# A change to a kernel

A Trainium2 kernel in Tile for eight cores. Each change is traced through the code before it is run; then its result is given, and at the end why.

## The inputs

From the reference program:

~~~python
D_MODEL = 2048
BATCH = 1
SEQ = 256
DEPTH = 1
D_MIX = D_MODEL
HEAD_DIM = 128
D_MLSTM = D_MIX // 2
D_FOX = D_MIX // 4
D_CONV = D_MIX - D_MLSTM - D_FOX
MLSTM_HEADS = D_MLSTM // HEAD_DIM
FOX_HEADS = D_FOX // HEAD_DIM
MLSTM_CONV_WIDTH = 4
CONV_WIDTH = 31
D_FF = 4 * D_MODEL
MLSTM_CHUNK = 128
FOX_Q_BLOCK = 128
EPS = 1e-6
IN_SPLITS = (D_MLSTM, D_MLSTM, D_MLSTM, D_MLSTM, MLSTM_HEADS, MLSTM_HEADS,
             D_FOX, D_FOX, D_FOX, FOX_HEADS, D_CONV, D_CONV)
D_IN = 4 * D_MLSTM + 2 * MLSTM_HEADS + 3 * D_FOX + FOX_HEADS + 2 * D_CONV
MLSTM_F_OFF = 4 * D_MLSTM + MLSTM_HEADS
FOX_F_OFF = 4 * D_MLSTM + 2 * MLSTM_HEADS + 3 * D_FOX
kernel_name = "hybrid_mlstm_fox_conformer_trunk"
_first_inputs = setup_float32
_narrow_inputs = setup_float32
~~~

The reference program's inputs, by name, type and shape, before any split over the cores:

~~~text
x: bfloat16 [1, 256, 2048]
norm_mix: bfloat16 [1, 2048]
w_in: bfloat16 [1, 2048, 6676]
b_in: bfloat16 [1, 6676]
mlstm_conv_w: bfloat16 [1, 4, 2048]
mlstm_conv_b: bfloat16 [1, 2048]
mlstm_head_norm: bfloat16 [1, 8, 128]
fox_head_norm: bfloat16 [1, 4, 128]
conv_dw_w: bfloat16 [1, 31, 512]
conv_dw_b: bfloat16 [1, 512]
conv_ln_g: bfloat16 [1, 512]
conv_ln_b: bfloat16 [1, 512]
w_out: bfloat16 [1, 2048, 2048]
norm_ffn: bfloat16 [1, 2048]
w_up: bfloat16 [1, 2048, 8192]
w_down: bfloat16 [1, 8192, 2048]
final_norm: bfloat16 [2048]
~~~

## The kernel

This version passes the check below.

~~~python
import contextlib
import math
import concourse.bass as bass
from concourse import mybir
BF = mybir.dt.bfloat16
F32 = mybir.dt.float32
AF = mybir.ActivationFunctionType
OP = mybir.AluOpType
AX = mybir.AxisListType
A3 = ("core_a", "core_b", "hbm")
G8 = [list(range(8))]
EPS = 1e-6
SCALE = 128 ** -0.5
def input_shard_spec():
    return {
        "w_out": (None, None, A3),
        "w_up": (None, None, A3),
        "w_down": (None, A3, None),
        "conv_dw_w": (None, None, A3),
        "conv_dw_b": (None, A3),
        "mlstm_head_norm": (None, A3, None),
        "fox_head_norm": (None, ("core_a", "core_b"), None),
    }
def kernel(tc, ins, outs):
    nc = tc.nc
    out = outs[0]
    V, S, T, P, Y = nc.vector, nc.scalar, nc.tensor, nc.gpsimd, nc.sync
    w_in = ins["w_in"][0].rearrange("(k p) n -> p k n", p=128)
    b_in = ins["b_in"]
    def after(a, b):
        tc.add_manual_dep(a.ins, b.ins.name,
                          mybir.DependencyInfo(mybir.DependencyClass.Sync, mybir.DependencyReason.DATA), reason="order")
    with contextlib.ExitStack() as st:
        st.enter_context(tc.manual_schedule())
        sb = st.enter_context(tc.sbuf_pool(name="sb", bufs=1))
        wk = st.enter_context(tc.sbuf_pool(name="wk", bufs=2))
        psp = st.enter_context(tc.psum_pool(name="psp", bufs=7))
        psd = st.enter_context(tc.psum_pool(name="psd", bufs=1))
        def ps(shape=(128, 512), dt=F32):
            return psp.tile(list(shape), dt, name="ps", tag="ps")
        def tl(shape, dt, name, tag=None):
            return sb.tile(list(shape), dt, name=name, **({"tag": tag} if tag else {}))
        pida = S.partition_id()
        ones = tl([128, 256], BF, "ones")
        V.memset(ones[:], 1.0)
        pwm = psd.tile([128, 512], F32, name="pwm")
        def warm(n):
            for _ in range(n):
                T.matmul(pwm[:, 0:256], lhsT=ones[:, 0:128], rhs=ones[:], start=True, stop=True)
        warm(15)
        onesf = tl([128, 256], F32, "onesf")
        P.memset(onesf[:], 1.0)
        identf = tl([128, 128], F32, "identf")
        P.affine_select(out=identf[:], in_=onesf[:, 0:128], pattern=[[1, 128]], compare_op=OP.is_equal, fill=0.0,
                        base=0, channel_multiplier=-1)
        ident = tl([128, 128], BF, "ident")
        V.tensor_copy(ident[:], identf[:])
        prm = tl([32, 128], BF, "prm")
        x = tl([128, 2, 2048], BF, "x", "tx")
        xs = ins["x"][0].rearrange("(t p) d -> p t d", p=128)
        P.dma_start(out=prm[0:16, :], in_=ins["norm_mix"].rearrange("a (k p) -> (a k) p", p=128))
        P.dma_start(out=prm[16:32, :], in_=ins["norm_ffn"].rearrange("a (k p) -> (a k) p", p=128))
        pidp = P.partition_id()
        prm2 = tl([51, 128], BF, "prm2")
        V.memset(prm2[:], 0.0)
        br = tl([1, 1236], BF, "br")
        BM, BFX, BU, BMC, BCB, BG = 0, 512, 768, 896, 1152, 1216
        mc = ins["mlstm_conv_w"][0]
        cw = ins["conv_dw_w"][0]
        gfin = tl([128, 256], BF, "gfin")
        smalls = [
            (br[:, BG:BG + 16], b_in[:, 4096:4112]),
            (br[:, BG + 16:BG + 20], b_in[:, 5648:5652]),
            (br[:, BM:BM + 512], b_in[:, bass.ds(pidp * 512, 512)]),
            (prm2[1:32, 0:64], cw),
            (prm2[0:31, 64:128], cw),
            (br[:, BU:BU + 128].rearrange("o (g n) -> o g n", g=2),
             b_in[:, 5652:6676].rearrange("o (g n) -> o g n", g=2)[:, :, bass.ds(pidp * 64, 64)]),
            (prm2[32:33, :].rearrange("o (g n) -> o g n", g=2), ins["conv_dw_b"][:, :].unsqueeze(1).to_broadcast([1, 2, 64])),
            (prm2[33:37, :], mc[:, bass.ds(pidp * 128, 128)]),
            (prm2[37:41, :], mc[:, bass.ds(pidp * 128 + 1024, 128)]),
            (br[:, BMC:BMC + 256].rearrange("o (g n) -> o g n", g=2),
             ins["mlstm_conv_b"].rearrange("o (g n) -> o g n", g=2)[:, :, bass.ds(pidp * 128, 128)]),
            (prm2[41:42, :], ins["mlstm_head_norm"][0]),
            (prm2[42:43, :], ins["fox_head_norm"][0]),
        ] + [(prm2[r0:r0 + 4, :].rearrange("q (r p) -> q r p", r=8), ins[nm].rearrange("o (r q p) -> (o q) r p", r=8, q=4))
             for (r0, nm) in ((43, "conv_ln_g"), (47, "conv_ln_b"))] + [
            (br[:, BFX:BFX + 256], b_in[:, bass.ds(pidp * 256 + 4112, 256)]),
        ]
        smalls.sort(key=lambda p: p[0].tensor.name.startswith("br"))
        wM = tl([128, 16, 512], BF, "wM", "twM")
        wG = tl([128, 16, 20], BF, "wG")
        wC = tl([128, 16, 128], BF, "wC")
        wF = tl([128, 16, 256], BF, "wF", "twF")
        wO = tl([128, 16, 256], BF, "wO")
        wU = tl([128, 16, 1024], BF, "wU")
        wDn = tl([128, 8, 2048], BF, "wDn")
        wo = ins["w_out"][0]
        wu = ins["w_up"][0].rearrange("(k p) n -> p k n", p=128)
        wd = ins["w_down"][0].rearrange("(k p) n -> p k n", p=128)
        bulk = []
        def big(out_, in_, q=Y, depth=4):
            bulk.append(q.dma_start(out=out_, in_=in_))
            if len(bulk) > depth:
                after(bulk[-1], bulk[-1 - depth])
        def xload(hh):
            for t in range(2):
                Y.dma_start(out=x[:, t, hh * 1024:(hh + 1) * 1024], in_=xs[:, t, hh * 1024:(hh + 1) * 1024])
        xload(0)
        big(wM[:, 0:2, :], w_in[:, 0:2, bass.ds(pida * 512, 512)], q=S)
        S.preload_act_table_set("natural_log_exp_and_others")
        xload(1)
        pid = Y.partition_id()
        for i in range(1, 8):
            big(wM[:, 2 * i:2 * i + 2, :], w_in[:, 2 * i:2 * i + 2, bass.ds(pid * 512, 512)])
        big(wG[:, :, 0:16], w_in[:, :, 4096:4112])
        big(wG[:, :, 16:20], w_in[:, :, 5648:5652])
        for i in range(2):
            big(wC[:, 8 * i:8 * i + 8, 0:64], w_in[:, 8 * i:8 * i + 8, bass.ds(pid * 64 + 5652, 64)])
            big(wC[:, 8 * i:8 * i + 8, 64:128], w_in[:, 8 * i:8 * i + 8, bass.ds(pid * 64 + 6164, 64)])
        for i in range(4):
            big(wF[:, 4 * i:4 * i + 4, :], w_in[:, 4 * i:4 * i + 4, bass.ds(pid * 256 + 4112, 256)])
        for i in range(3):
            big(wO[:, 4 * i:4 * i + 4, :], wo[512 * i:512 * i + 512, :].rearrange("(k p) n -> p k n", p=128))
        woc = wo[1536:2048, :].rearrange("(r q p) n -> r p q n", r=8, q=4)
        for r in range(8):
            Y.dma_start(out=wO[16 * r:16 * r + 16, 12:16, :], in_=woc[r])
        def loadU(hf, ks, gate=None):
            for i in ks:
                big(wU[:, 2 * i:2 * i + 2, hf * 512:(hf + 1) * 512], wu[:, 2 * i:2 * i + 2, hf * 512:(hf + 1) * 512])
                if gate is not None and i == ks[0]:
                    after(bulk[-1], gate)
        loadU(0, range(4))
        fn = ins["final_norm"].rearrange("(c n) -> c n", c=8)
        for a in range(16):
            Y.dma_start(out=gfin[8 * a:8 * a + 8, :], in_=fn)
        for o, i in smalls:
            P.dma_start(out=o, in_=i)
        epsc = tl([128, 1], F32, "epsc")
        V.memset(epsc[:], EPS)
        lneps = tl([128, 1], F32, "lneps")
        V.memset(lneps[:], math.log(EPS))
        msrc = tl([128, 8, 260], BF, "msrc")
        fsrc = tl([128, 8, 256], BF, "fsrc")
        mflat = msrc[:].rearrange("p r n -> p (r n)")
        fflat = fsrc[:].rearrange("p r n -> p (r n)")
        V.memset(mflat.bitcast(F32), 0.0)
        V.memset(fflat.bitcast(F32), 0.0)
        yb = tl([128, 144], BF, "yb")
        V.memset(yb[:].bitcast(F32), 0.0)
        o128 = tl([128, 128], BF, "o128")
        V.memset(o128[:], 1.0 / 128)
        m512 = tl([128, 128], BF, "m512")
        V.memset(m512[:], 1.0 / 512)
        trib = tl([128, 256], BF, "trib")
        P.affine_select(out=trib[:], in_=ones[:], pattern=[[1, 256]], compare_op=OP.is_ge, fill=0.0,
                        base=0, channel_multiplier=-1)
        zerof = tl([128, 384], F32, "zerof")
        P.memset(zerof[:], 0.0)
        MK = tl([128, 384], F32, "MK")
        P.affine_select(out=MK[:, 0:256], in_=zerof[:, 0:256], pattern=[[1, 256]], compare_op=OP.is_ge, fill=1e30,
                        base=0, channel_multiplier=-1)
        P.affine_select(out=MK[:, 256:384], in_=zerof[:, 0:128], pattern=[[1, 128]], compare_op=OP.is_ge, fill=1e30,
                        base=0, channel_multiplier=-1)
        MF = tl([128, 384], F32, "MF")
        P.affine_select(out=MF[:], in_=zerof[:], pattern=[[-1, 384]], compare_op=OP.is_ge, fill=-1e30,
                        base=128, channel_multiplier=1)
        kp = tl([128, 135], mybir.dt.int32, "kp")
        P.iota(kp[:], pattern=[[0, 135]], base=0, channel_multiplier=1)
        jp = tl([128, 135], mybir.dt.int32, "jp")
        P.iota(jp[:], pattern=[[1, 135]], base=0, channel_multiplier=0)
        mdst = tl([128, 8, 260], BF, "mdst")
        fdst = tl([128, 8, 256], BF, "fdst")
        ycs = tl([128, 2, 4, 16], BF, "ycs")
        ycg = tl([128, 4, 256], BF, "ycg")
        yag = tl([128, 8, 128], BF, "yag")
        ymg = tl([128, 8, 256], BF, "ymg")
        x2g = tl([128, 8, 2, 256], BF, "x2g")
        s2g = tl([128, 8, 2], F32, "s2g")
        xq = tl([128, 16, 16], BF, "xq")
        mdf = mdst[:].rearrange("p r n -> p (r n)")
        ff = fdst[:].rearrange("p r n -> p (r n)")
        rsd = [mflat[:, 0:2048], fflat]
        fgt = [mdf[:, 0:2048].rearrange("p (r n) -> p r n", r=8), fdst[:]]
        shared = [msrc, fsrc, mdst, fdst, ycs, ycg, yag, ymg, x2g, s2g, xq]
        cc = st.enter_context(tc.collective(replica_groups=G8, shared_outs=[s[:] for s in shared], sems=16))
        sem = iter(cc.sems)
        def trig(dst, src, s=None, **kw):
            s = next(sem) if s is None else s
            n = cc.remote_dma_broadcast_einops(dst, src, remote_sem=s, **kw)
            return s, n, dst
        def recv(h):
            cc.wait_inc(h[0], h[1], acquire=[h[2]])
        def xchg(dst, src, **kw):
            recv(trig(dst, src, **kw))
        pt = ps([128, 32], BF)
        T.transpose(pt[:], prm[:], ident[0:32, 0:32])
        pc = tl([128, 32], F32, "pc")
        V.tensor_copy(pc[:], pt[:])
        hT = tl([128, 16, 256], BF, "hT", "thT")
        ss = tl([128, 4], F32, "ss")
        scr = tl([128, 1024], BF, "scr", "scr")
        scr2 = tl([128, 1024], BF, "scr2", "scr2")
        def squares(h):
            S.activation(scr[:], x[:, 0, h * 1024:(h + 1) * 1024], AF.Square, accum_out=ss[:, h * 2:h * 2 + 1])
            V.scalar_tensor_tensor(out=scr2[:], in0=x[:, 1, h * 1024:(h + 1) * 1024], scalar=1.0,
                                   in1=x[:, 1, h * 1024:(h + 1) * 1024],
                                   op0=OP.mult, op1=OP.mult, accum_out=ss[:, h * 2 + 1:h * 2 + 2])
        def xpose(kk):
            pp = ps([128, 2, 256])
            for t in range(2):
                for j in range(2):
                    k = 2 * kk + j
                    T.matmul(pp[:, j, t * 128:(t + 1) * 128], lhsT=x[:, t, k * 128:(k + 1) * 128], rhs=ident[:],
                             start=True, stop=True)
            for j in range(2):
                k = 2 * kk + j
                if kk % 2 == 0:
                    V.tensor_scalar(hT[:, k, :], pp[:, j, :], pc[:, k:k + 1], None, OP.mult)
                else:
                    S.activation(hT[:, k, :], pp[:, j, :], AF.Copy, scale=pc[:, k:k + 1])
        pM = [ps() for _ in range(2)]
        def projM(k):
            for j in range(4):
                T.matmul(pM[j // 2][:, (j % 2) * 256:(j % 2) * 256 + 256], lhsT=wM[:, k, j * 128:(j + 1) * 128],
                         rhs=hT[:, k, :], start=(k == 0 and j % 2 == 0), stop=False)
        for kk in range(4):
            xpose(kk)
        projM(0)
        projM(1)
        xpose(4)
        xpose(5)
        projM(2)
        projM(3)
        xpose(6)
        xpose(7)
        squares(0)
        squares(1)
        ms = tl([128, 2], F32, "ms")
        V.tensor_tensor(out=ms[:], in0=ss[:, 0:2], in1=ss[:, 2:4], op=OP.add)
        rs = tl([128, 4], F32, "rs")
        S.activation(ms[:], ms[:], AF.Ln, scale=1.0 / 2048, bias=epsc[:])
        S.activation(rs[:, 0:2], ms[:], AF.Exp, scale=-0.5)
        sqb = tl([128, 2], BF, "sqb")
        S.activation(sqb[:], ms[:], AF.Exp, scale=0.5)
        pidv = V.partition_id()
        pidt = T.partition_id()
        for k in range(4, 16):
            projM(k)
            if k == 8:
                pt2 = ps([128, 51], BF)
                T.transpose(pt2[:], prm2[:], ident[0:51, 0:51])
                pc2 = tl([128, 51], F32, "pc2")
                V.tensor_copy(pc2[:], pt2[:])
                hpc = tl([128, 51], F32, "hpc")
                V.tensor_scalar(hpc[:], pc2[:], 0.5, None, OP.mult)
                I2 = tl([128, 64], F32, "I2")
                V.tensor_add(I2[:], identf[:, 0:64], identf[:, 64:128])
                hbr = tl([1, 256], BF, "hbr")
                V.tensor_scalar(hbr[:], br[:, BMC:BMC + 256], 0.5, None, OP.mult)
                pbg = ps([128, 20])
                T.matmul(pbg[:], lhsT=ones[0:1, 0:128], rhs=br[:, BG:BG + 20], start=True, stop=True)
                bgf = tl([128, 20], F32, "bgf")
                V.tensor_copy(bgf[:], pbg[:])
                mdiag = tl([128, 8, 128], BF, "mdiag")
                cdiag = tl([128, 16, 2, 64], BF, "cdiag")
                for o in range(2):
                    P.tensor_tensor(out=cdiag[:, :, o, :], in0=I2[:].unsqueeze(1).to_broadcast([128, 16, 64]),
                                    in1=hpc[:, 0:32].rearrange("p (m o) -> p m o", o=2)[:, :, 1 - o:2 - o].to_broadcast([128, 16, 64]),
                                    op=OP.mult)
                V.tensor_tensor(out=mdiag[:], in0=identf[:].unsqueeze(1).to_broadcast([128, 8, 128]),
                                in1=hpc[:, 33:41].unsqueeze(2).to_broadcast([128, 8, 128]), op=OP.mult)
            if k == 12:
                pr_ = ps()
                for t in range(2):
                    T.matmul(pr_[:, t * 128:(t + 1) * 128], lhsT=rs[:, t:t + 1].to_broadcast([128, 128]), rhs=identf[:],
                             start=True, stop=True)
                    T.matmul(pr_[0:1, 256 + t * 128:256 + (t + 1) * 128], lhsT=sqb[:, t:t + 1], rhs=ident[:],
                             start=True, stop=True)
                R = tl([128, 256], F32, "R")
                S.activation(R[:], pr_[:, 0:256], AF.Copy)
                srow = tl([1, 256], BF, "srow")
                V.tensor_copy(srow[:], pr_[0:1, 256:512])
        for j in range(4):
            T.matmul(pM[j // 2][:, (j % 2) * 256:(j % 2) * 256 + 256], lhsT=br[:, BM + j * 128:BM + (j + 1) * 128],
                     rhs=srow[:], start=False, stop=(j % 2 == 1))
        for i in range(2):
            V.tensor_tensor(out=msrc[:, bass.ds((pidv % 2) * 4 + 2 * i, 2), 4:260], in0=pM[i][:].rearrange("p (j n) -> p j n", j=2),
                            in1=R[:].unsqueeze(1).to_broadcast([128, 2, 256]), op=OP.mult)
        xown = tl([128, 2, 256], BF, "xown")
        gown = tl([128, 2], F32, "gown")
        V.tensor_copy(gown[:], pc[:, bass.ds(pidv * 2 + 16, 2)])
        xchg(mdst[:], msrc[:], rearrange="R p S f -> S p R f")
        pG = ps([128, 2, 20])
        for t in range(2):
            for k in range(16):
                T.matmul(pG[:, t, :], lhsT=hT[:, k, t * 128:(t + 1) * 128], rhs=wG[:, k, :], start=(k == 0), stop=(k == 15))
        gf = tl([128, 2, 3], F32, "gf")
        for t in range(2):
            V.scalar_tensor_tensor(out=gf[:, t, 0:2], in0=pG[:, t, 0:16].rearrange("p (g h) -> p g h", g=2)[:, :, bass.ds(pidv, 1)].rearrange("p g o -> p (g o)"),
                                   scalar=rs[:, t:t + 1],
                                   in1=bgf[:, 0:16].rearrange("p (g h) -> p g h", g=2)[:, :, bass.ds(pidv, 1)].rearrange("p g o -> p (g o)"),
                                   op0=OP.mult, op1=OP.add)
            V.scalar_tensor_tensor(out=gf[:, t, 2:3], in0=pG[:, t, bass.ds(pidv // 2 + 16, 1)], scalar=rs[:, t:t + 1],
                                   in1=bgf[:, bass.ds(pidv // 2 + 16, 1)], op0=OP.mult, op1=OP.add)
        ag = tl([128, 2, 2], F32, "ag")
        mn = tl([128, 2, 2], F32, "mn")
        V.tensor_scalar(mn[:], gf[:, :, 1:3], 0.0, None, OP.min)
        V.scalar_tensor_tensor(out=ag[:], in0=mn[:], scalar=2.0, in1=gf[:, :, 1:3], op0=OP.mult, op1=OP.subtract)
        S.activation(ag[:], ag[:], AF.Exp)
        S.activation(ag[:], ag[:], AF.Ln, bias=1.0)
        S.preload_act_table_set("exp_and_others")
        V.tensor_copy(xown[:], x[:, :, bass.ds(pidv * 256, 256)])
        nL = tl([128, 2, 2], F32, "nL")
        nh = tl([128, 2, 2, 3], BF, "nh")
        V.tensor_tensor(out=nL[:], in0=ag[:], in1=mn[:], op=OP.subtract)
        V.tensor_copy(nh[:, 0, :, 1:3], nL[:])
        V.tensor_copy(nh[:, 0, :, 0:1], gf[:, :, 0:1])
        V.tensor_tensor(out=nh[:, 1, :, 1:3], in0=nL[:], in1=nh[:, 0, :, 1:3], op=OP.subtract)
        V.tensor_tensor(out=nh[:, 1, :, 0:1], in0=gf[:, :, 0:1], in1=nh[:, 0, :, 0:1], op=OP.subtract)
        pug = ps()
        for k in range(16):
            T.matmul(pug[:, 0:256], lhsT=wC[:, k, :], rhs=hT[:, k, :], start=(k == 0), stop=False)
        T.matmul(pug[:, 0:256], lhsT=br[:, BU:BU + 128], rhs=srow[:], start=False, stop=True)
        ug = tl([128, 256], F32, "ug")
        V.tensor_tensor(out=ug[:], in0=pug[:, 0:256], in1=R[:], op=OP.mult)
        eg = tl([64, 256], F32, "eg")
        S.activation(eg[:], ug[64:128, :], AF.Tanh, scale=0.5)
        eg2 = eg[:].rearrange("p (n b) -> p b n", b=2)
        ug2 = ug[0:64, :].rearrange("p (n b) -> p b n", b=2)
        for o in range(2):
            V.scalar_tensor_tensor(out=yb[64 * o:64 * o + 64, 15:143], in0=eg2[:, o, :], scalar=1.0, in1=ug2[:, o, :],
                                   op0=OP.add, op1=OP.mult)
        pB = ps()
        nb = lambda e, t, j: nh[:, e, t, j:j + 1].to_broadcast([128, 128])
        def cums(dst, j, first, last):
            for e in range(2):
                T.matmul(dst[:, 0:256], lhsT=nb(e, 0, j), rhs=trib[:], start=(first and e == 0), stop=False)
                T.matmul(dst[:, 128:256], lhsT=nb(e, 1, j), rhs=trib[:, 0:128], start=False, stop=(last and e == 1))
        cums(pB[:, 256:512], 1, True, False)
        for e in range(2):
            for t in range(2):
                T.matmul(pB[:, 256 + t * 128:384 + t * 128], lhsT=nb(e, t, 0), rhs=ident[:], start=False, stop=False)
        cums(pB[:, 0:256], 1, False, True)
        pac = ps()
        for e in range(2):
            T.matmul(pac[:, 0:1], lhsT=trib[:, 0:128], rhs=nh[:, e, 0, 1:2], start=(e == 0), stop=False)
            T.matmul(pac[:, 1:2], lhsT=trib[:, 128:256], rhs=nh[:, e, 0, 1:2], start=False, stop=False)
            T.matmul(pac[:, 1:2], lhsT=trib[:, 0:128], rhs=nh[:, e, 1, 1:2], start=False, stop=False)
        cums(pac[:, 256:512], 2, False, True)
        acol = tl([128, 2], F32, "acol")
        V.tensor_tensor(out=acol[:], in0=pac[:, 0:2], in1=gf[:, :, 0:1].rearrange("p t o -> p (t o)"), op=OP.add)
        M = tl([128, 256], F32, "M")
        V.tensor_tensor_scan(out=M[:], data0=pB[:, 256:512], data1=zerof[:, 0:256], initial=0.0, op0=OP.max, op1=OP.max)
        D = tl([128, 384], F32, "D")
        V.scalar_tensor_tensor(out=D[:, 0:256], in0=M[:], scalar=acol[:, 0:1], in1=MK[:, 0:256], op0=OP.subtract, op1=OP.max)
        V.scalar_tensor_tensor(out=D[:, 256:384], in0=M[:, 128:256], scalar=acol[:, 1:2], in1=MK[:, 256:384],
                               op0=OP.subtract, op1=OP.max)
        pF = ps()
        for k in range(8):
            for j in range(2):
                T.matmul(pF[:, j * 256:(j + 1) * 256], lhsT=wF[:, k, j * 128:(j + 1) * 128], rhs=hT[:, k, :],
                         start=(k == 0 and j == 0), stop=False)
        mo = pidt // 4
        ma = pida // 4
        S.activation(D[:], D[:], AF.Exp, scale=-1.0)
        emt = tl([128, 256], F32, "emt")
        V.tensor_tensor(out=emt[:], in0=pB[:, 0:256], in1=M[:], op=OP.subtract)
        V.tensor_scalar(emt[:], emt[:], 27.0, None, OP.min)
        S.activation(emt[:], emt[:], AF.Exp, scale=2.0, bias=lneps[:])
        comb = tl([128, 256], F32, "comb")
        V.tensor_tensor(out=comb[:], in0=pac[:, 256:512], in1=MF[:, bass.ds((1 - pidv % 2) * 128, 256)], op=OP.add)
        pcc = ps()
        for m in range(16):
            T.matmul(pcc[:, 0:128], lhsT=cdiag[:, m, :, :].rearrange("p o c -> p (o c)"), rhs=yb[:, m:m + 128],
                     start=(m == 0), stop=(m == 15))
        ycl = tl([128, 128], BF, "ycl")
        S.activation(ycl[:], pcc[:, 0:128], AF.Identity, bias=pc2[:, 32:33])
        xchg(ycs[:].rearrange("p b q n -> p (b q) n"), ycl[:], rearrange="R (g p) (S n) -> S (R p) g n", sizes={"g": 8, "n": 16})
        pvt = ps([128, 256], BF)
        for t in range(2):
            T.transpose(pvt[:, t * 128:(t + 1) * 128], mdf[:, bass.ds(mo * 260 + 4 * 260 + 4 + t * 128, 128)], ident[:])
        vsb = tl([128, 2, 128], BF, "vsb")
        S.activation(vsb[:].rearrange("p t n -> p (t n)"), pvt[:], AF.Copy)
        og = tl([128, 256], F32, "og")
        S.activation(og[:], mdf[:, bass.ds(ma * 260 + 6 * 260 + 4, 256)], AF.Tanh, scale=0.5)
        V.tensor_scalar(og[:], og[:], 1.0, hpc[:, 41:42], OP.add, OP.mult)
        for k in range(8, 16):
            if k == 15:
                pm = ps()
                for q in range(4):
                    T.matmul(pm[:, 0:32], lhsT=m512[:], rhs=ycs[:, :, q, :], start=(q == 0), stop=(q == 3))
                xc = tl([128, 2, 4, 16], F32, "xc")
                V.tensor_tensor(out=xc[:], in0=ycs[:], in1=pm[:, 0:32].rearrange("p (b n) -> p b n", b=2).unsqueeze(2).to_broadcast([128, 2, 4, 16]), op=OP.subtract)
                sqc = tl([128, 2, 4, 16], BF, "sqc")
                S.activation(sqc[:], xc[:], AF.Square)
                P.tensor_tensor(out=xc[:], in0=xc[:], in1=pc2[:, 43:47].unsqueeze(1).unsqueeze(3).to_broadcast([128, 2, 4, 16]), op=OP.mult)
            for j in range(2):
                T.matmul(pF[:, j * 256:(j + 1) * 256], lhsT=wF[:, k, j * 128:(j + 1) * 128], rhs=hT[:, k, :],
                         start=(k == 0 and j == 0), stop=False)
        for j in range(2):
            T.matmul(pF[:, j * 256:(j + 1) * 256], lhsT=br[:, BFX + j * 128:BFX + (j + 1) * 128], rhs=srow[:],
                     start=False, stop=(j == 1))
        f4 = fsrc[:, bass.ds((pidv % 2) * 4, 4), :].rearrange("p (j d) f -> p j d f", d=2)
        for j in range(2):
            V.tensor_tensor(out=f4[:, j, 0, :], in0=pF[:, j * 256:(j + 1) * 256], in1=R[:], op=OP.mult)
        fe = V.tensor_copy(f4[:, :, 1, :], f4[:, :, 0, :])
        loadU(0, range(4, 8), fe)
        xchg(fdst[:], fsrc[:], rearrange="R p S f -> S p R f")
        pcv = [ps(), ps()]
        tqk = tl([128, 512], F32, "tqk")
        qks = tl([128, 512], BF, "qks")
        for j in range(2):
            for w in range(4):
                T.matmul(pcv[j][:, 0:256], lhsT=mdiag[:, j * 4 + w, :],
                         rhs=mdf[:, bass.ds(mo * 260 + 520 * j + 1 + w, 256)], start=(w == 0), stop=False)
            T.matmul(pcv[j][:, 0:256], lhsT=hbr[:, j * 128:(j + 1) * 128], rhs=ones[0:1, :],
                     start=False, stop=True)
            S.activation(tqk[:, j * 256:(j + 1) * 256], pcv[j][:, 0:256], AF.Tanh)
        pv = ps()
        for q in range(4):
            T.matmul(pv[:, 0:32], lhsT=m512[:], rhs=sqc[:, :, q, :], start=(q == 0), stop=(q == 3))
        V.scalar_tensor_tensor(out=qks[:, 0:256], in0=tqk[:, 0:256], scalar=1.0, in1=pcv[0][:, 0:256], op0=OP.add, op1=OP.mult)
        S.preload_act_table_set("natural_log_exp_and_others")
        rc = tl([128, 32], F32, "rc")
        S.activation(rc[:], pv[:, 0:32], AF.Ln, bias=epsc[:])
        S.activation(rc[:], rc[:], AF.Exp, scale=-0.5)
        V.scalar_tensor_tensor(out=qks[:, 256:512], in0=tqk[:, 256:512], scalar=1.0, in1=pcv[1][:, 0:256], op0=OP.add, op1=OP.mult)
        warm(3)
        pS = ps()
        T.matmul(pS[:, 0:256], lhsT=qks[:, 256:384], rhs=qks[:, 0:256], start=True, stop=True)
        T.matmul(pS[:, 256:384], lhsT=qks[:, 384:512], rhs=qks[:, 128:256], start=True, stop=True)
        warm(3)
        pw = tl([128, 384], BF, "pw")
        V.scalar_tensor_tensor(out=pw[:], in0=pS[:, 0:384], scalar=SCALE, in1=D[:], op0=OP.mult, op1=OP.mult)
        V.tensor_tensor(out=xc[:], in0=xc[:], in1=rc[:].rearrange("p (b n) -> p b n", b=2).unsqueeze(2).to_broadcast([128, 2, 4, 16]), op=OP.mult)
        pn = ps()
        T.matmul(pn[:, 0:256], lhsT=vsb[:, 0, :], rhs=pw[:, 0:256], start=True, stop=False)
        T.matmul(pn[:, 128:256], lhsT=vsb[:, 1, :], rhs=pw[:, 256:384], start=False, stop=True)
        pL = ps()
        T.matmul(pL[:, 0:256], lhsT=ff[:, bass.ds(mo * 256 + (pidt % 2) * 128, 128)], rhs=ff[:, bass.ds(mo * 256 + 512, 256)],
                 start=True, stop=True)
        L = tl([128, 256], F32, "L")
        V.scalar_tensor_tensor(out=L[:], in0=pL[:, 0:256], scalar=-SCALE, in1=comb[:], op0=OP.mult, op1=OP.subtract)
        V.tensor_tensor(out=xc[:], in0=xc[:], in1=pc2[:, 47:51].unsqueeze(1).unsqueeze(3).to_broadcast([128, 2, 4, 16]), op=OP.add)
        V.tensor_scalar(xc[:], xc[:], -44.0, None, OP.max)
        mx = tl([128, 1], F32, "mx")
        V.tensor_reduce(out=mx[:], in_=L[:], op=OP.min, axis=AX.X)
        pdn = ps()
        T.matmul(pdn[:, 0:256], lhsT=ones[:, 0:128], rhs=pw[:, 0:256], start=True, stop=False)
        T.matmul(pdn[:, 128:256], lhsT=ones[:, 0:128], rhs=pw[:, 256:384], start=False, stop=True)
        pvf = ps([128, 256], BF)
        for t in range(2):
            T.transpose(pvf[:, t * 128:(t + 1) * 128], ff[:, bass.ds(mo * 256 + 1024 + t * 128, 128)], ident[:])
        sqm = tl([128, 256], BF, "sqm")
        S.activation(sqm[:], pn[:, 0:256], AF.Square)
        dm = tl([128, 256], F32, "dm")
        S.activation(dm[:], pdn[:, 0:256], AF.Square, scale=EPS ** 0.5)
        va = tl([128, 2, 128], BF, "va")
        S.activation(va[:].rearrange("p t n -> p (t n)"), pvf[:], AF.Copy)
        ec = tl([128, 2, 4, 16], F32, "ec")
        S.activation(ec[:], xc[:], AF.Exp, scale=-1.0)
        pr = tl([128, 256], BF, "pr")
        S.activation(pr[:], L[:], AF.Exp, bias=mx[:], scale=-1.0)
        S.activation(ec[:], ec[:], AF.Ln, bias=1.0)
        S.activation(ec[:], ec[:], AF.Exp, scale=-1.0)
        yc = tl([128, 4, 32], BF, "yc")
        P.tensor_tensor(out=yc[:].rearrange("p q (n b) -> p b q n", b=2), in0=ec[:], in1=xc[:], op=OP.mult)
        xC = trig(ycg[:].rearrange("p q (r t) -> p q r t", r=8), yc[:], repeat="R p q t -> S p q R t")
        pq = ps()
        T.matmul(pq[:, 0:256], lhsT=o128[:], rhs=sqm[:], start=True, stop=True)
        warm(4)
        V.tensor_tensor(out=dm[:], in0=dm[:], in1=emt[:], op=OP.max)
        rm = tl([128, 256], F32, "rm")
        V.tensor_tensor(out=rm[:], in0=pq[:, 0:256], in1=dm[:], op=OP.add)
        pT = ps([128, 256], BF)
        for t in range(2):
            T.transpose(pT[:, t * 128:(t + 1) * 128], pr[:, t * 128:(t + 1) * 128], ident[:])
        warm(2)
        prT = tl([128, 256], BF, "prT")
        V.tensor_copy(prT[:], pT[:])
        V.tensor_tensor(out=og[:], in0=pn[:, 0:256], in1=og[:], op=OP.mult)
        S.activation(rm[:], rm[:], AF.Ln)
        S.activation(rm[:], rm[:], AF.Exp, scale=-0.5)
        pO = ps()
        for t in range(2):
            T.matmul(pO[:, 0:128], lhsT=va[:, t, :], rhs=prT[:, t * 128:(t + 1) * 128], start=(t == 0), stop=False)
        for t in range(2):
            T.matmul(pO[:, 128:256], lhsT=ones[:, 0:128], rhs=prT[:, t * 128:(t + 1) * 128], start=False, stop=(t == 1))
        warm(2)
        yml = tl([128, 256], BF, "yml")
        V.tensor_tensor(out=yml[:], in0=og[:], in1=rm[:], op=OP.mult)
        xM = trig(ymg[:], yml[:], repeat="R p f -> S p R f")
        sqa = tl([128, 128], BF, "sqa")
        S.activation(sqa[:], pO[:, 0:128], AF.Square)
        es = tl([1, 128], BF, "es")
        S.activation(es[:], pO[0:1, 128:256], AF.Square, scale=EPS ** 0.5)
        pOg = tl([128, 128], F32, "pOg")
        V.tensor_scalar(pOg[:], pO[:, 0:128], pc2[:, 42:43], None, OP.mult)
        pOs = ps()
        T.matmul(pOs[:, 0:128], lhsT=o128[:], rhs=sqa[:], start=True, stop=False)
        T.matmul(pOs[:, 0:128], lhsT=ones[0:1, 0:128], rhs=es[:], start=False, stop=True)
        ra = tl([128, 128], F32, "ra")
        S.activation(ra[:], pOs[:, 0:128], AF.Ln)
        S.activation(ra[:], ra[:], AF.Exp, scale=-0.5)
        yal = tl([128, 128], BF, "yal")
        V.tensor_tensor(out=yal[:], in0=pOg[:], in1=ra[:], op=OP.mult)
        xA = trig(yag[:], yal[:], repeat="R p f -> S p R f")
        recv(xC)
        recv(xM)
        recv(xA)
        x2l = tl([128, 2, 256], BF, "x2l")
        h2l = tl([128, 2, 256], BF, "h2l")
        yav = yag[:].rearrange("p (h b) f -> p h (b f)", b=2)
        px = [ps() for _ in range(2)]
        for j in range(2):
            for t in range(2):
                T.matmul(px[j][:, t * 128:(t + 1) * 128], lhsT=xown[:, t, j * 128:(j + 1) * 128], rhs=ident[:], start=(t == 0), stop=False)
        for j in range(2):
            for q in range(4):
                T.matmul(px[j][:, 0:256], lhsT=wO[:, 12 + q, j * 128:(j + 1) * 128], rhs=ycg[:, q, :], start=False, stop=False)
        warm(3)
        x2h = []
        for j in range(2):
            for h in range(8):
                T.matmul(px[j][:, 0:256], lhsT=wO[:, h, j * 128:(j + 1) * 128], rhs=ymg[:, h, :], start=False, stop=False)
            for h in range(4):
                T.matmul(px[j][:, 0:256], lhsT=wO[:, 8 + h, j * 128:(j + 1) * 128], rhs=yav[:, h, :], start=False, stop=(h == 3))
            if j == 0:
                S.activation(h2l[:, j, 0:128], px[j][:, 0:128], AF.Copy, scale=gown[:, j:j + 1])
                x2h.append(trig(x2g[:, :, j, 0:128], h2l[:, j, 0:128], repeat="R p f -> S p R f"))
                V.tensor_scalar(h2l[:, j, 128:256], px[j][:, 128:256], gown[:, j:j + 1], None, OP.mult)
                x2h.append(trig(x2g[:, :, j, 128:256], h2l[:, j, 128:256], repeat="R p f -> S p R f"))
            else:
                S.activation(h2l[:, j, :], px[j][:, 0:256], AF.Copy, scale=gown[:, j:j + 1])
                x2h.append(trig(x2g[:, :, j, :], h2l[:, j, :], repeat="R p f -> S p R f"))
            hh = V.tensor_copy(x2l[:, j, :], px[j][:, 0:256])
        for h in x2h:
            recv(h)
        sq2 = tl([128, 2, 256], BF, "sq2")
        S.activation(sq2[:], x2l[:], AF.Square)
        loadU(1, range(8), hh)
        for i in range(8):
            for c in range(2):
                big(wDn[:, i, c * 1024:(c + 1) * 1024], wd[:, i, c * 1024:(c + 1) * 1024])
        order = [(r, j) for j in range(2) for r in range(8)]
        act = tl([128, 8, 256], BF, "act", "twF")
        for half in range(2):
            pu = [ps() for _ in range(2)]
            if half == 0:
                for c in range(2):
                    for n in range(8):
                        for f in range(4):
                            T.matmul(pu[f // 2][:, (f % 2) * 256 + c * 128:(f % 2) * 256 + c * 128 + 128],
                                     lhsT=wU[:, 2 * n, f * 128:(f + 1) * 128], rhs=x2g[:, n, 0, c * 128:(c + 1) * 128],
                                     start=(n == 0 and c == 0 and f % 2 == 0), stop=False)
            for n, (r, j) in enumerate(order):
                for f in range(4):
                    if half == 0 and n < 8:
                        continue
                    fi = half * 4 + f
                    T.matmul(pu[f // 2][:, (f % 2) * 256:(f % 2) * 256 + 256], lhsT=wU[:, 2 * r + j, fi * 128:(fi + 1) * 128],
                             rhs=x2g[:, r, j, :], start=(n == 0 and f % 2 == 0), stop=(n == 15 and f % 2 == 1))
                if half == 0 and n == 8:
                    pss = ps()
                    for t in range(2):
                        for jj in range(2):
                            T.matmul(pss[:, t:t + 1], lhsT=sq2[:, jj, t * 128:(t + 1) * 128], rhs=ones[:, 0:1], start=(jj == 0), stop=(jj == 1))
                    s2l = tl([128, 2], F32, "s2l")
                    V.tensor_copy(s2l[:], pss[:, 0:2])
                    pxt = ps([128, 2, 128], BF)
                    for jj in range(2):
                        T.transpose(pxt[:, jj, :], x2l[:, jj, 0:128], ident[:])
                    x2t = tl([128, 256], BF, "x2t")
                    V.tensor_copy(x2t[:], pxt[:].rearrange("p j n -> p (j n)"))
                    sx = next(sem)
                    n1 = cc.remote_dma_broadcast_einops(xq[:], x2l[:, :, 128:256], remote_sem=sx,
                                                        rearrange="R p j (S n) -> S p (R j) n", sizes={"n": 16})
                    n2 = cc.remote_dma_broadcast_einops(s2g[:], s2l[:], remote_sem=sx, repeat="R p f -> S p R f")
                    cc.wait_inc(sx, n1 + n2, acquire=[xq[:], s2g[:]])
            for f in range(2):
                fi = half * 4 + f * 2
                ru = sb.tile([128, 512], F32, name="ru", tag=("scr", "scr2")[f])
                S.activation(ru[:], pu[f][:], AF.Relu)
                V.tensor_tensor(out=act[:, fi:fi + 2, :].rearrange("p a n -> p (a n)"), in0=ru[:], in1=ru[:], op=OP.mult)
            if half == 0:
                r2 = tl([128, 2], F32, "r2")
                V.reduce_sum(r2[:], s2g[:].rearrange("p r t -> p t r"), axis=AX.X)
                V.tensor_scalar(r2[:], r2[:], 1.0 / 2048, EPS, OP.mult, OP.add)
                V.reciprocal(r2[:], r2[:])
                xp = tl([128, 8, 2, 128], BF, "xp", "thT")
                V.memset(xp[:].rearrange("p c j n -> p (c j n)").bitcast(F32), 0.0)
                for c in range(8):
                    V.tensor_copy(xp[:, c, :, :].rearrange("p j (a c) -> p j a c", c=8)[:, :, :, c],
                                  xq[:, 2 * c:2 * c + 2, :])
                kq = tl([128, 135], mybir.dt.int32, "kq")
                Z = tl([128, 135], BF, "Z")
                V.tensor_scalar(kq[:], kp[:], 15, None, OP.bitwise_and)
                V.tensor_scalar(kq[:], kq[:], 8.0, 7.0, OP.mult, OP.add)
                V.tensor_tensor(out=Z[:], in0=kq[:], in1=jp[:], op=OP.is_equal)
                Gm = tl([128, 128], F32, "Gm")
                V.tensor_scalar(kp[:], kp[:], 120, None, OP.bitwise_and)
                V.tensor_scalar(jp[:], jp[:], 120, None, OP.bitwise_and)
                V.tensor_tensor(out=Gm[:], in0=kp[:, 0:128], in1=jp[:, 0:128], op=OP.is_equal)
        stga = tl([128, 2, 2048], BF, "stga", "twM")
        ov = out[0].rearrange("(t r a) (c f) -> t (a c) r f", t=2, r=8, c=8)
        pfs = [None, None]
        frs = [None, None]
        def send(t, a, b):
            xchg(rsd[t][:, a:b], stga[:, t, a:b], rearrange="R (S a) c -> S (R a) c")
        def part(t, a, b, s=None):
            return trig(rsd[t][:, a:b], stga[:, t, a:b], s, rearrange="R (S a) c -> S (R a) c")
        def resid():
            for k in range(16):
                T.matmul(pfs[1][:, (k % 2) * 128:(k % 2) * 128 + 128], lhsT=xp[:, k // 2, k % 2, :], rhs=ident[:],
                         start=(k == 0), stop=False)
        def fin_sum(t, cs):
            for c in cs:
                T.matmul(pfs[t][:, 0:256], lhsT=Z[:, 7 - c:135 - c], rhs=rsd[t][:, c * 256:(c + 1) * 256],
                         start=(t == 0 and c == 0), stop=(c == 7))
        def fin_sq(t):
            fs = wk.tile([128, 256], F32, name="fs")
            fss = wk.tile([128, 1], F32, name="fss")
            frs[t] = fss
            S.activation(fs[:], pfs[t][:, 0:256], AF.Square, accum_out=fss[:])
        def fin_out(t, parts):
            pg = ps()
            T.matmul(pg[:, 0:1], lhsT=Gm[:], rhs=frs[t][:], start=True, stop=True)
            fr = wk.tile([128, 1], F32, name="fr")
            S.activation(fr[:], pg[:, 0:1], AF.Ln, scale=1.0 / 2048, bias=epsc[:])
            S.activation(fr[:], fr[:], AF.Exp, scale=-0.5)
            fo = wk.tile([128, 256], BF, name="fo")
            V.scalar_tensor_tensor(out=fo[:], in0=pfs[t][:, 0:256], scalar=fr[:], in1=gfin[:], op0=OP.mult, op1=OP.mult)
            n = 128 // parts
            for i in range(parts):
                xchg(fgt[t][i * n:(i + 1) * n], fo[i * n:(i + 1) * n, :], repeat="R p f -> S p R f")
            return [(Y if i == 0 else S, ov[t][i * n:(i + 1) * n], fgt[t][i * n:(i + 1) * n]) for i in range(parts)]
        for t in range(2):
            cols = [(0, 512), (512, 1024), (1024, 1536), (1536, 2048)] if t == 0 else \
                [(0, 512), (512, 1024), (1024, 1536), (1536, 1792), (1792, 2048)]
            pdv = [ps()[:, 0:b - a] for (a, b) in cols]
            for i, (a, b) in enumerate(cols):
                for f in range(4):
                    T.matmul(pdv[i], lhsT=act[:, f, t * 128:(t + 1) * 128], rhs=wDn[:, f, a:b],
                             start=(f == 0), stop=False)
            if t == 1:
                pfs[0] = ps()
                fin_sum(0, range(8))
                fin_sq(0)
            for i, (a, b) in enumerate(cols):
                for f in range(4, 8):
                    T.matmul(pdv[i], lhsT=act[:, f, t * 128:(t + 1) * 128], rhs=wDn[:, f, a:b],
                             start=False, stop=(f == 7))
                    if t == 1 and i == 0 and f == 6:
                        st0 = fin_out(0, 1)
                if i % 2 == 1 or i == 4:
                    ev = V.tensor_scalar(stga[:, t, a:b], pdv[i], r2[:, t:t + 1], None, OP.mult)
                else:
                    S.activation(stga[:, t, a:b], pdv[i], AF.Copy, scale=r2[:, t:t + 1])
                if t == 1 and i == 1:
                    send(1, 0, 1024)
                if t == 1 and i == 3:
                    h3 = part(1, 1024, 1792)
            if t == 0:
                V.tensor_tensor(out=stga[:, 0, bass.ds(pidv * 256, 256)], in0=stga[:, 0, bass.ds(pidv * 256, 256)],
                                in1=x2t[:], op=OP.add)
                send(0, 0, 2048)
        h4 = part(1, 1792, 2048, h3[0])
        cc.wait_inc(h3[0], h3[1] + h4[1], acquire=[rsd[1][:, 1024:2048]])
        pfs[1] = ps()
        resid()
        fin_sum(1, range(8))
        fin_sq(1)
        for q, o_, i_ in st0:
            after(q.dma_start(out=o_, in_=i_), ev)
        for q, o_, i_ in fin_out(1, 2):
            q.dma_start(out=o_, in_=i_)
~~~

## The check

Each version is built for the chip and then run in the instruction-level simulator with its race detector on. The run must end, and the outputs must be finite and agree with the reference within bounds. A version can fail by a data race, a semaphore race, a deadlock, NaN or inf, wrong values, a read of memory that it has not written, or a refusal by the build. The simulator fills memory that was never written with NaN and refuses most reads of bytes that still belong to an earlier tile. Tile gives a tile its slot at its first write; tiles of one tag take their slots in the order in which the code first writes them, while other ready work may be reordered; a deadlock over slots is found when the kernel is built.

## Change 1, to the kernel above

~~~diff
--- before.py
+++ after.py
@@ -177,13 +177,13 @@
         ymg = tl([128, 8, 256], BF, "ymg")
         x2g = tl([128, 8, 2, 256], BF, "x2g")
         s2g = tl([128, 8, 2], F32, "s2g")
-        xq = tl([128, 16, 16], BF, "xq")
+        xq = tl([128, 256], BF, "xq")
         mdf = mdst[:].rearrange("p r n -> p (r n)")
         ff = fdst[:].rearrange("p r n -> p (r n)")
         rsd = [mflat[:, 0:2048], fflat]
         fgt = [mdf[:, 0:2048].rearrange("p (r n) -> p r n", r=8), fdst[:]]
         shared = [msrc, fsrc, mdst, fdst, ycs, ycg, yag, ymg, x2g, s2g, xq]
-        cc = st.enter_context(tc.collective(replica_groups=G8, shared_outs=[s[:] for s in shared], sems=16))
+        cc = st.enter_context(tc.collective(replica_groups=G8, shared_outs=[s[:] for s in shared], sems=17))
         sem = iter(cc.sems)
         def trig(dst, src, s=None, **kw):
             s = next(sem) if s is None else s
@@ -568,14 +568,15 @@
                             T.matmul(pss[:, t:t + 1], lhsT=sq2[:, jj, t * 128:(t + 1) * 128], rhs=ones[:, 0:1], start=(jj == 0), stop=(jj == 1))
                     s2l = tl([128, 2], F32, "s2l")
                     V.tensor_copy(s2l[:], pss[:, 0:2])
-                    pxt = ps([128, 2, 128], BF)
-                    for jj in range(2):
-                        T.transpose(pxt[:, jj, :], x2l[:, jj, 0:128], ident[:])
-                    x2t = tl([128, 256], BF, "x2t")
-                    V.tensor_copy(x2t[:], pxt[:].rearrange("p j n -> p (j n)"))
+                    pxt = ps([128, 2, 2, 128], BF)
+                    for t in range(2):
+                        for jj in range(2):
+                            T.transpose(pxt[:, t, jj, :], x2l[:, jj, t * 128:(t + 1) * 128], ident[:])
+                    x2t = tl([128, 2, 256], BF, "x2t")
+                    V.tensor_copy(x2t[:].rearrange("p t n -> p (t n)"), pxt[:].rearrange("p t j n -> p (t j n)"))
                     sx = next(sem)
-                    n1 = cc.remote_dma_broadcast_einops(xq[:], x2l[:, :, 128:256], remote_sem=sx,
-                                                        rearrange="R p j (S n) -> S p (R j) n", sizes={"n": 16})
+                    n1 = cc.remote_dma_broadcast_einops(xq[:], x2t[:, 1, :], remote_sem=sx,
+                                                        rearrange="R (S a) c -> S (R a) c", sizes={"a": 16})
                     n2 = cc.remote_dma_broadcast_einops(s2g[:], s2l[:], remote_sem=sx, repeat="R p f -> S p R f")
                     cc.wait_inc(sx, n1 + n2, acquire=[xq[:], s2g[:]])
             for f in range(2):
@@ -588,16 +589,17 @@
                 V.reduce_sum(r2[:], s2g[:].rearrange("p r t -> p t r"), axis=AX.X)
                 V.tensor_scalar(r2[:], r2[:], 1.0 / 2048, EPS, OP.mult, OP.add)
                 V.reciprocal(r2[:], r2[:])
-                xp = tl([128, 8, 2, 128], BF, "xp", "thT")
-                V.memset(xp[:].rearrange("p c j n -> p (c j n)").bitcast(F32), 0.0)
-                for c in range(8):
-                    V.tensor_copy(xp[:, c, :, :].rearrange("p j (a c) -> p j a c", c=8)[:, :, :, c],
-                                  xq[:, 2 * c:2 * c + 2, :])
                 kq = tl([128, 135], mybir.dt.int32, "kq")
                 Z = tl([128, 135], BF, "Z")
                 V.tensor_scalar(kq[:], kp[:], 15, None, OP.bitwise_and)
                 V.tensor_scalar(kq[:], kq[:], 8.0, 7.0, OP.mult, OP.add)
                 V.tensor_tensor(out=Z[:], in0=kq[:], in1=jp[:], op=OP.is_equal)
+                kr = tl([128, 128], mybir.dt.int32, "kr")
+                Pm = tl([128, 128], BF, "Pm")
+                V.tensor_scalar(kr[:], kp[:, 0:128], 4, None, OP.logical_shift_right)
+                V.tensor_tensor(out=kr[:], in0=kr[:], in1=kq[:, 0:128], op=OP.add)
+                V.tensor_scalar(kr[:], kr[:], -7.0, None, OP.add)
+                V.tensor_tensor(out=Pm[:], in0=kr[:], in1=jp[:, 0:128], op=OP.is_equal)
                 Gm = tl([128, 128], F32, "Gm")
                 V.tensor_scalar(kp[:], kp[:], 120, None, OP.bitwise_and)
                 V.tensor_scalar(jp[:], jp[:], 120, None, OP.bitwise_and)
@@ -606,14 +608,13 @@
         ov = out[0].rearrange("(t r a) (c f) -> t (a c) r f", t=2, r=8, c=8)
         pfs = [None, None]
         frs = [None, None]
+        fgs = [None, None]
         def send(t, a, b):
             xchg(rsd[t][:, a:b], stga[:, t, a:b], rearrange="R (S a) c -> S (R a) c")
         def part(t, a, b, s=None):
             return trig(rsd[t][:, a:b], stga[:, t, a:b], s, rearrange="R (S a) c -> S (R a) c")
         def resid():
-            for k in range(16):
-                T.matmul(pfs[1][:, (k % 2) * 128:(k % 2) * 128 + 128], lhsT=xp[:, k // 2, k % 2, :], rhs=ident[:],
-                         start=(k == 0), stop=False)
+            T.matmul(pfs[1][:, 0:256], lhsT=Pm[:], rhs=xq[:], start=True, stop=False)
         def fin_sum(t, cs):
             for c in cs:
                 T.matmul(pfs[t][:, 0:256], lhsT=Z[:, 7 - c:135 - c], rhs=rsd[t][:, c * 256:(c + 1) * 256],
@@ -623,6 +624,9 @@
             fss = wk.tile([128, 1], F32, name="fss")
             frs[t] = fss
             S.activation(fs[:], pfs[t][:, 0:256], AF.Square, accum_out=fss[:])
+            fg = wk.tile([128, 256], F32, name="fg")
+            fgs[t] = fg
+            V.tensor_tensor(out=fg[:], in0=pfs[t][:, 0:256], in1=gfin[:], op=OP.mult)
         def fin_out(t, parts):
             pg = ps()
             T.matmul(pg[:, 0:1], lhsT=Gm[:], rhs=frs[t][:], start=True, stop=True)
@@ -630,11 +634,10 @@
             S.activation(fr[:], pg[:, 0:1], AF.Ln, scale=1.0 / 2048, bias=epsc[:])
             S.activation(fr[:], fr[:], AF.Exp, scale=-0.5)
             fo = wk.tile([128, 256], BF, name="fo")
-            V.scalar_tensor_tensor(out=fo[:], in0=pfs[t][:, 0:256], scalar=fr[:], in1=gfin[:], op0=OP.mult, op1=OP.mult)
-            n = 128 // parts
-            for i in range(parts):
-                xchg(fgt[t][i * n:(i + 1) * n], fo[i * n:(i + 1) * n, :], repeat="R p f -> S p R f")
-            return [(Y if i == 0 else S, ov[t][i * n:(i + 1) * n], fgt[t][i * n:(i + 1) * n]) for i in range(parts)]
+            V.tensor_scalar(fo[:], fgs[t][:], fr[:], None, OP.mult)
+            for a, b in parts:
+                xchg(fgt[t][a:b], fo[a:b, :], repeat="R p f -> S p R f")
+            return [((Y, S, Y)[i], ov[t][a:b], fgt[t][a:b]) for i, (a, b) in enumerate(parts)]
         for t in range(2):
             cols = [(0, 512), (512, 1024), (1024, 1536), (1536, 2048)] if t == 0 else \
                 [(0, 512), (512, 1024), (1024, 1536), (1536, 1792), (1792, 2048)]
@@ -652,8 +655,11 @@
                     T.matmul(pdv[i], lhsT=act[:, f, t * 128:(t + 1) * 128], rhs=wDn[:, f, a:b],
                              start=False, stop=(f == 7))
                     if t == 1 and i == 0 and f == 6:
-                        st0 = fin_out(0, 1)
-                if i % 2 == 1 or i == 4:
+                        st0 = fin_out(0, [(0, 128)])
+                if i == 4:
+                    S.activation(stga[:, t, a + 128:b], pdv[i][:, 128:256], AF.Copy, scale=r2[:, t:t + 1])
+                    ev = V.tensor_scalar(stga[:, t, a:a + 128], pdv[i][:, 0:128], r2[:, t:t + 1], None, OP.mult)
+                elif i % 2 == 1:
                     ev = V.tensor_scalar(stga[:, t, a:b], pdv[i], r2[:, t:t + 1], None, OP.mult)
                 else:
                     S.activation(stga[:, t, a:b], pdv[i], AF.Copy, scale=r2[:, t:t + 1])
@@ -663,7 +669,7 @@
                     h3 = part(1, 1024, 1792)
             if t == 0:
                 V.tensor_tensor(out=stga[:, 0, bass.ds(pidv * 256, 256)], in0=stga[:, 0, bass.ds(pidv * 256, 256)],
-                                in1=x2t[:], op=OP.add)
+                                in1=x2t[:, 0, :], op=OP.add)
                 send(0, 0, 2048)
         h4 = part(1, 1792, 2048, h3[0])
         cc.wait_inc(h3[0], h3[1] + h4[1], acquire=[rsd[1][:, 1024:2048]])
@@ -673,5 +679,5 @@
         fin_sq(1)
         for q, o_, i_ in st0:
             after(q.dma_start(out=o_, in_=i_), ev)
-        for q, o_, i_ in fin_out(1, 2):
+        for q, o_, i_ in fin_out(1, [(0, 64), (64, 96), (96, 128)]):
             q.dma_start(out=o_, in_=i_)
~~~

### Trace

1. The diff, hunk by hunk.
 - `xq` goes from `[128, 16, 16]` to `[128, 256]` bf16, and `sems` from 16 to 17.
 - `pxt` becomes `[128, 2, 2, 128]` bf16 in tag `ps` with four transposes. `x2t` becomes `[128, 2, 256]`. The `sx` broadcast sends `x2t[:, 1, :]` by token rows.
 - `xp` (tag `thT`) goes. `kr` (int32) and `Pm` (bf16), both `[128, 128]`, arrive in `sb`.
 - `resid` becomes one matmul. `fin_sq` gains `fg`, `[128, 256]` F32 in `wk`, and `fin_out` reads it.
 - `fin_out` takes a list of row ranges. The last output has three: 64, 32 and 32 rows.
 - The evacuation at `i == 4` is split between ScalarE and VectorE. The t=0 residual add reads `x2t[:, 0, :]`.

2. Do 17 semaphores suffice? In order: `mdst` 1, `ycs` 2, `fdst` 3, `xC` 4, `xM` 5, `xA` 6, the three of `x2h` 7 to 9, `sx` 10, `send(0, ...)` 11, the first `fin_out` 12, `send(1, 0, 1024)` 13, `h3` 14. `h4` is passed `h3[0]`. The last `fin_out` takes 15, 16 and 17. The count fits exactly, and no exchange shares a semaphore newly.

3. Does `pxt` fit its bank, and are its writes legal? 2·2·128 bf16 elements take 1024 of 2048 bytes. Each output is 128 dense elements starting at a multiple of 256 bytes, so every two-element pair is an aligned word. The Trainium skill's PSUM page says that a bf16 transpose overwrites and never accumulates, so four in one bank keep their data. The copy reads all four after they are written.

4. Is the new `xq` layout the one `resid` needs? `x2l[p, j, tok]` holds feature `j*128+p` of the core's 256. After the transposes `x2t[tok, t, j*128+p]` holds it by token. The pattern `R (S a) c -> S (R a) c` with a=16 gives destination S the row `R*16+a`, which is token `128+S*16+a`, with R's 256 features. Both sides hold 128 by 256 per core. `n1 + n2` is still waited on with `acquire=[xq[:], s2g[:]]`, ahead of `resid`.

5. Does `Pm` route the rows as `Z` does? `Z[k, j]` is one where `j = (k&15)*8+7`. The slice `7-c:135-c` thus sends row `R*16+a` to output `a*8+c`. The residual of R's columns must land at `a*8+R`.
 - `kr` is `k>>4`, plus `kq` = `(k&15)*8+7`, less 7. For k=0 it is 0, for k=17 it is 1+8=9, for k=127 it is 7+120=127.
 - `kp` and `jp` are masked with 120 only after `Pm`, so both still hold plain indices.
 - The integers are far below 2^24, hence exact.
 So `Pm` is the right permutation.

6. Is the accumulation in `pfs[1]` still opened properly? The single matmul has `start=True` over columns 0:256. `fin_sum(1, ...)` has `start=(t == 0 and c == 0)`, which is false, and stops at c=7. The bits are cleared once and the eight later matmuls add. This closes.

7. Who writes `fg` before it is read? `fin_sq(0)` and `fin_sq(1)` each write it before the matching `fin_out`. The ScalarE square and the VectorE multiply read one bank. The skill's PSUM page makes a simultaneous read by two engines a collision, but Tile serializes same-bank pairs of engines within a tensor. The two readers of `pdv[4]`, columns 0:128 and 128:256, are ordered the same way. The two halves cover 1792:1920 and 1920:2048 of `stga`, and `h4` sends both.

8. Do the PSUM slots cycle? At t=1 there are five `pdv`, `pfs[0]` and `pg`: seven live with seven buffers, as many as before. `pfs[0]` is last read by `fg`, earlier than its old reader `fo`. `pfs[1]` takes a slot after evacuations that do not depend on it. No cycle appears.

9. Do the row ranges match? 0:64, 64:96 and 96:128 cover 128 rows, start at quadrant boundaries, and the queue tuple has three entries.

10. Does SBUF still hold everything? Removing `xp` frees nothing, because `hT` keeps tag `thT` at 8192 bytes. The total is near the limit, so bytes per partition follow, each tile rounded up to 32.
 - `ones` to `gfin`, with `x`: 14016.
 - `wM` 16384, `wG` 640, `wC` 4096, `wF` 8192, `wO` 8192, `wU` and `wDn` 32768 each: total 117056.
 - `epsc` through `jp`, with `msrc`, `fsrc` and the masks: total 132384.
 - `mdst`, `fdst`, `ycs`, `ycg`, `yag`, `ymg`, `x2g`, `s2g`, `xq`: total 157856.
 - `pc`, `hT`, `ss`, `scr`, `scr2`: total 170304.
 - `ms` through `gown`, with `mdiag` and `cdiag`: total 180448.
 - `gf` through `comb`: total 187296.
 - `ycl` through `mx`: total 194880.
 - `sqm` through `yal`: total 202048.
 - `x2l`, `h2l`, `sq2`, `s2l`, the old `x2t`, `r2`, `kq`, `Z`, `Gm`: total 207040.
 - `wk`, two buffers each of `fs`, `fss`, `fr`, `fo`: 3200, total 210240 before the change.
 `act`, `stga` and `ru` sit in earlier tags and add nothing.

11. The growth is 512 for `x2t`, 512 for `kr`, 256 for `Pm` and 2·1024 for `fg`: 3328 bytes, total 213568. The skill's SBUF page gives 224 KiB less a 16 KiB descriptor scratch, 208 KiB or 212992 bytes. The sum is 576 bytes over. Is the rounding to blame? Rounding adds about 550 bytes in all, so the bare sum is near 213018, still some 26 bytes over.

12. Could a tag be reclaimed? Slots belong to a tag for the pool's life, both pools stay open in `st`, and the code shares space by naming tags such as `twM` and `thT`. None of the new tiles names one. The page says "≈208 KiB", so a slightly different reserve would decide otherwise. The old total fits under 212992 and the new one does not.

13. Weighing: semaphores, layout, permutation, accumulation and bank use all close. The one fault found is space, met at the build before any instruction runs, and the same on every schedule. Its margin is small, which leaves real doubt. The forecast is a refusal by the build because `fg`, `kr`, `Pm` and the wider `x2t` do not fit.

Verdict before the run: the build refuses it (chance of passing: 31 in 100).

### Result

The version was refused by the build.

~~~text
ValueError: Not enough space for pool "wk" with 5.125 kb per partition, max_allocated=0 in MemoryType.SB. There was 4.40625 kb per partition left
Pool allocated at kernel.py:44
~~~

## Trying a fix

Step 11 found this shortage. Pool `wk` needs 5.125 kb with `fg`; 4.40625 kb is left, so 736 bytes are missing. Moving the 1024-byte `x2t` into tag `thT`, which the removed `xp` vacated and whose `hT` is dead by then, supplies them.

~~~diff
--- before.py
+++ after.py
@@ -573,5 +573,5 @@
                         for jj in range(2):
                             T.transpose(pxt[:, t, jj, :], x2l[:, jj, t * 128:(t + 1) * 128], ident[:])
-                    x2t = tl([128, 2, 256], BF, "x2t")
+                    x2t = tl([128, 2, 256], BF, "x2t", "thT")
                     V.tensor_copy(x2t[:].rearrange("p t n -> p (t n)"), pxt[:].rearrange("p t j n -> p (t j n)"))
                     sx = next(sem)
~~~

Space left for `wk` rises to 5.40625 kb against 5.125 kb. `x2t` fits in the 8192-byte slot of `hT`, whose last reader is the `pF` projection, well before the transposes; no later tile asks for `thT`, so no slot cycle arises. The layout, the permutation and the semaphore count stay as traced. The remaining risk is a fault the refusal hid, such as a limit on the 32-row broadcasts. Chance of passing: 84 in 100.

The patched version passed the check.

The run confirms the space repair, though the patched version was not run on a chip. It cures the fault: every tile is still stored, and `wk` fits with 288 bytes spare. `x2t` now waits for the readers of `hT`, but its transposes already followed those matmuls on TensorE, so no overlap is visibly given up. The 32-row broadcasts passed too, within the whole version and not tested alone.

## Why change 1 failed

The deciding rule comes from the message: a pool must fit in what remains of the partition. Before the change `wk` needed 3200 bytes and 5792 were left, so 2592 spare bytes protected these lines. The change adds 3328, of which 1280 in `sb` and 2048 in `wk`. Neither part alone goes past the limit; it takes both. The build refuses, so there is no program.

The trace in hindsight. The forecast was right. Steps 10 and 11 decided it. A recount of the printed tiles gives the same total, 208320 for `sb` and 5248 for `wk`, and the same 550 bytes or so of rounding.

One number differs: step 11 says "576 bytes over", while the message gives 736. The 160 bytes between them are in no printed tile; step 11 set the sum against exactly 212992, which the skill page gives only as about 208 KiB. The message settles the doubt of steps 11 and 12 over rounding and reserve. What steps 2 to 9 checked was not run for this version; the patched version keeps those lines, except that `x2t` of steps 1 and 4 lies in tag `thT`, and passed the check.

To carry over. When a change adds a tile to a rotating pool in a kernel whose SBUF is nearly full, multiply it by `bufs`, add the whole partition up in bytes, and count nothing as freed when the removed tile shared a tag with one that stays and is at least as large.
